# A change to a kernel

A Trainium2 kernel in Tile. Each change is traced through the code before it is run; then its result is given, and at the end why.

## The inputs

From the reference program:

~~~python
D_MODEL = 1024
BATCH = 1
SEQ = 512
DEPTH = 2
CHUNK = 64
Q_BLOCK = 128
HEAD_DIM = 128
N_MIX_HEADS = D_MODEL // HEAD_DIM
MIX_WIDTH = N_MIX_HEADS * HEAD_DIM
A_HEADS = N_MIX_HEADS // 2
B_HEADS = N_MIX_HEADS - A_HEADS
C_HEADS = N_MIX_HEADS // 2
D_HEADS = N_MIX_HEADS - C_HEADS
A_HALF = HEAD_DIM // 2
A_W = A_HEADS * HEAD_DIM
B_W = B_HEADS * HEAD_DIM
C_W = C_HEADS * HEAD_DIM
D_W = D_HEADS * HEAD_DIM
CONV_W = 4
ROPE_THETA = 10000.0
RMS_EPS = 1e-6
PLE_DIM = 256
N_GROUPS = 4
EXPERTS_PER_GROUP = 4
N_EXPERTS = N_GROUPS * EXPERTS_PER_GROUP
TOP_K_IN_GROUP = 2
EXPERT_FF = D_MODEL // 2
EVEN_SPLITS = (A_W, A_W, A_W, B_W, B_W, B_W, B_W, B_HEADS, B_HEADS)
ODD_SPLITS = (C_W, C_W, C_W, C_W, C_HEADS, C_HEADS, D_W, D_W, D_W, D_HEADS)
EVEN_IN = sum(EVEN_SPLITS)
ODD_IN = sum(ODD_SPLITS)
kernel_name = 'hybrid_chunk_causal_trunk'
_first_inputs = setup_inputs
_narrow_inputs = setup_inputs
~~~

The reference program's inputs, by name, type and shape:

~~~text
x: float32 [1, 512, 1024]
p: float32 [2, 1, 512, 256]
norm_mix: float32 [2, 1024]
norm_ffn: float32 [2, 1024]
norm_final: float32 [1024]
ab_w_in: float32 [1, 1024, 3592]
ab_w_out: float32 [1, 1024, 1024]
a_lam_q1: float32 [1, 64]
a_lam_k1: float32 [1, 64]
a_lam_q2: float32 [1, 64]
a_lam_k2: float32 [1, 64]
a_subln: float32 [1, 128]
b_conv: float32 [1, 4, 1024]
b_igate_bias: float32 [1, 4]
b_fgate_bias: float32 [1, 4]
b_norm: float32 [1, 128]
cd_w_in: float32 [1, 1024, 3596]
cd_w_out: float32 [1, 1024, 1024]
c_conv: float32 [1, 4, 1536]
c_a_log: float32 [1, 4]
c_dt_bias: float32 [1, 4]
c_norm: float32 [1, 128]
d_fgate_bias: float32 [1, 4]
moe_w_group: float32 [2, 1024, 4]
moe_b_group: float32 [2, 4]
moe_w_router: float32 [2, 1024, 16]
moe_b_router: float32 [2, 16]
moe_w_gate: float32 [2, 16, 1024, 512]
moe_w_up: float32 [2, 16, 1024, 512]
moe_w_down: float32 [2, 16, 512, 1024]
ple_w_gate: float32 [2, 1024, 1024]
ple_w_proj: float32 [2, 256, 1024]
~~~

## The kernel

This version passes the check below. Parts that the changes do not touch are left out, as marked.

~~~python
import math
from contextlib import ExitStack
import concourse.bass as bass
import concourse.tile as tile
from concourse import mybir
from concourse._compat import with_exitstack
F32 = mybir.dt.float32
F32R = mybir.dt.float32r
BF = mybir.dt.bfloat16
I32 = mybir.dt.int32
AF = mybir.ActivationFunctionType
OP = mybir.AluOpType
AX = mybir.AxisListType
S = 512
DM = 1024
T = 4
KD = 8
NH = 4
HD = 128
NE = 16
FF = 512
EPS = 1e-6
NEG = -1e30
NX = 7
C_ID, C_IOTA, C_I16, C_E128, C_ONE, C_PIDX, C_GLOB = 0, 128, 256, 272, 288, 289, 296
C_MT, C_CH, C_LT, C_SEL, C_LOAD = 296, 424, 552, 680, 392
C_MN, C_COS, C_SIN, C_EVEN = 688, 1200, 1712, 1536
C_BAND, C_MP, C_MS, C_ODD, C_END = 2224, 3120, 3248, 1152, 3376
P_SUB, P_BN, P_CN, P_CB, P_CC, P_GE, P_GO, P_GN, P_END = 0, 1, 2, 3, 35, 83, 86, 89, 105
LAST = 0
EARLY, AFTER = 4, 4
RINGS = (1, 1, 1, 1, 0, 0, 0, 2, 2, 2, 3, 2, 2, 2)
HB, XB, SB = 2, 2, 1
RAW, SPLIT, LOW, MORE = 3, 4, 4, 6
PRE = 1
MS = {mybir.EngineType.PE, mybir.EngineType.DVE, mybir.EngineType.Activation}
ALL = [mybir.EngineType.PE, mybir.EngineType.DVE, mybir.EngineType.Activation, mybir.EngineType.Pool, mybir.EngineType.SP]
SG = 3
HS = 2, 1, 1, 1
PLE = """pj 0 0;pg;pj 0 1;pj 0 2;pj 0 3;pg;pj 1 0;pj 1 1;pj 1 2;y 0;load 1;pg;pj 1 3;T 0;pg;y 1;
gate 0 0;T 1;ts 0 0;y 2;act 0 0;gate 0 1 0 6;T 2;gate 0 1 6 8;ts 0 1;y 3;load 2;tt 0 0;act 0 1;gate 0 2 0 6;T 3;gate 0 2 6 8;ts 0 2;tt 0 1;act 0 2;gate 0 3;pg;pg;pg;pg;
gate 1 0;ts 0 3;tt 0 2;act 0 3;gate 1 1;ts 1 0;tt 0 3;act 1 0;gate 1 2;ts 1 1;tt 1 0;act 1 1;gate 1 3;ts 1 2;tt 1 1;act 1 2;ts 1 3;tt 1 2;act 1 3;tt 1 3"""
DOWN = [(f, nh) for f in range(4) for nh in range(2)], [(f, nh) for nh in range(2) for f in range(4)]
XE, XK = 5, 3
RAWA = (0, 1, 2, 0, 1, 2, 0, 1)
RB = {"v": 4, "w": 8, "c0": 10, "c1": 10}
ODD_ORDER = ["C0", "C1", "V", "D0", "C2", "D1", "C3", ("C0", "C1"), "D2", ("D0", "C2"), "D3", ("D1", "C3"), ("D2", "D3")]
EVEN_OUT = [(0, 1, 2, 3), (4, 5, 6, 7)]
def _head(name):
    return int(name[1]) + (NH if name[0] == "D" else 0)
def _outs(heads):
    return [("out", nh, heads[i], heads[i + 1]) for nh in range(2) for i in range(0, len(heads), 2)]
def _layer_units(layer):
    if layer == 0:
# ... lines 55 to 60 left out
        for heads in EVEN_OUT:
            u += _outs(heads)
    else:
        u = [("gates", 1)]
        for o in ODD_ORDER:
            if o == "V":
                u += [("T", 8, k) for k in range(4)]
            elif isinstance(o, tuple):
                u += _outs([_head(n) for n in o])
            else:
                u += [("F", i, int(o[1])) for i in ((0, 1, 2, 3) if o[0] == "C" else (6, 7))]
    if len(u) % 2:
        u += [("pad",)]
    for e in range(NE + 1):
        u += [(m, e, k) if e < NE else ("pad",) for m in ("gate", "up") for k in range(4)]
        u += [("down", e - 1, k) if e else ("pad",) for k in range(4)]
    u += [("pp", 0), ("p", layer), ("pp", 1)]
    for nh in range(2):
        u += [("pg", nh, k) for k in range(4)]
    return u + [("pad",)]
UNITS = _layer_units(0) + _layer_units(1)
PADS = [0]
for c in range(len(UNITS) // 2):
    PADS.append(PADS[-1] + (UNITS[2 * c] == UNITS[2 * c + 1] == ("pad",)))
FIRST = [[i for i, u in enumerate(UNITS) if u == ("gate", 0, 0)][l] // 2 for l in range(2)]
@with_exitstack
def tile_hybrid_trunk(ctx, tc, x, wst, gains, small, lam, rwt, cst, out, stop=None):
    nc = tc.nc
    def pool_(name, bufs, **k):
        return tc.tile_pool(name=name, bufs=bufs, reuse_waits="tile", **k)
    const = ctx.enter_context(pool_("const", 1))
    st = ctx.enter_context(pool_("st", 2))
    dram = ctx.enter_context(tc.tile_pool(name="dram", bufs=1, space=bass.MemoryType.DRAM))
# ... lines 94 to 99 left out
    h = const.tile([128, T, DM], F32, name="h")
    sm = const.tile([128, P_END], F32, name="sm")
    cs = const.tile([128, C_GLOB], F32, name="cs")
    ident = cs[:, C_ID:C_ID + 128]
    iota = cs[:, C_IOTA:C_IOTA + 128]
    epsc = const.tile([128, 1], F32, name="epsc")
    nc.vector.memset(epsc, EPS)
    onesb = const.tile([128, 128], BF, name="onesb")
    nc.vector.memset(onesb, 1.0)
    identb = const.tile([128, 128], BF, name="identb")
    maskc = const.tile([128, 128], BF, name="maskc")
    maskq = const.tile([128, 128], BF, name="maskq")
    ltri = const.tile([128, 128], BF, name="ltri")
    sel = const.tile([36, NH], F32R, name="sel")
    oner = const.tile([128, 1], F32R, name="oner")
    class W:
        psum = turned = None
        banks = {}
        ring = ""
        pos = 0
        next = 0
        loaded = {}
        more = None
# ... lines 123 to 128 left out
    def transposed(cx):
        xtp = cx.enter_context(pool_("xt", 1))
        xt[:] = [xtp.tile([128, KD, S], F32R, name="xt" + i) for i in "hl"]
    def banks(cx, **n):
        W.psum = cx.enter_context(pool_("psum", 1, space=bass.MemoryType.PSUM))
        W.banks = n
        W.ring = "w"
    def pm(shape):
        return W.psum.tile(shape, F32, name="m", bufs=W.banks["m"])
    def pw(shape):
        n = W.ring if W.ring in W.banks else "w"
        return W.psum.tile(shape, F32, name=n, bufs=W.banks[n])
    def gain_bc(i, eng=None):
        g = gp.tile([128, DM], F32, name="gbc")
        (eng or nc.sync).dma_start(out=g, in_=gains[i:i + 1, :].to_broadcast([128, DM]))
        return g
    def load(src, eng=None, pool=None, c=None):
        ring = pool or rawp
        if W.rings and not pool:
            ring = W.rings[RINGS[(c - W.base - PADS[c]) % len(RINGS)]]
        r = ring.tile([128, 2, 1024], F32, name="raw")
        (eng or nc.sync).dma_start(out=r, in_=src)
        return r
    def split(src, a=None, place=None):
        hi, lo = place or [wp.tile([128, 1024], F32R, name=n) for n in ("whi", "wlo")]
        if place:
            src = src.rearrange("p (k c) -> p k c", c=hi.shape[2])
        nc.scalar.copy(hi, src)
        nc.vector.tensor_sub(lo, src, hi.bitcast(F32))
        if a:
            return (hi.rearrange("p (a b) -> p a b", a=a), lo.rearrange("p (a b) -> p a b", a=a))
        return hi, lo
    def ahead(eng=None, pool=None):
        c = W.next
        if 2 * c >= len(UNITS):
            return
        W.loaded[c] = load(wst[c], eng, pool, c)
        W.next += 1
    def load_x(t):
        nc.sync.dma_start(out=h[:, t, :], in_=x[t * 128:(t + 1) * 128, :])
# ... lines 169 to 176 left out
    nc.vector.tensor_copy(oner, cs[:, C_ONE:C_ONE + 1])
    def unit(kind, a=None, place=None):
        while UNITS[W.pos][0] == "pad":
            W.pos += 1
        assert UNITS[W.pos][0] == kind, (UNITS[W.pos], kind)
        c, half = divmod(W.pos, 2)
        if c not in W.loaded:
            W.next = c
            ahead()
        W.pos += 1
        return split(W.loaded[c][:, half, :], a, place=place)
    def mm3(ps, l, r, start, stop):
        mm(ps, l[0], r[0], start=start, stop=False)
        mm(ps, l[0], r[1], start=False, stop=False)
        mm(ps, l[1], r[0], start=False, stop=stop)
    def norm_scale(t, xn, r):
        ss = st.tile([128, 2], F32, name="nss", bufs=4)
        act(xn, h[:, t, :], AF.Square, accum_out=ss[:, 0:1])
        act(ss[:, 1:2], ss[:, 0:1], AF.Ln, bias=epsc, scale=1.0 / DM)
        act(r, ss[:, 1:2], AF.Exp, scale=-0.5)
    def norm_tile(t, gbc, xn):
        r = st.tile([128, 1], F32, name="nsr", bufs=4)
        norm_scale(t, xn, r)
        stt(xn, h[:, t, :], r, gbc, op0=OP.mult, op1=OP.mult)
        return xn
    def to_T(src, t, *halves):
        for half in halves or range(2):
            ps = pw([128, 4, 128])
            for d in range(4):
                k = 4 * half + d
                nc.tensor.transpose(ps[:, d, :], src[:, k * 128:(k + 1) * 128], ident)
            o = (slice(None), slice(4 * half, 4 * half + 4), slice(t * 128, (t + 1) * 128))
            nc.scalar.copy(xt[0][o], ps)
            last = nc.vector.tensor_sub(xt[1][o], ps, xt[0][o].bitcast(F32))
        return last
    def proj_f(w, parts=1):
        ps = pm([128, S])
        for i in range(parts):
            c = slice(i * S // parts, (i + 1) * S // parts)
            for k in range(KD):
                mm3(ps[:, c], (w[0][:, k, :], w[1][:, k, :]), (xt[0][:, k, c], xt[1][:, k, c]), k == 0, k == KD - 1)
        return ps
    def proj_t(emit):
        ps = [pm([128, 512]) for _ in range(T)]
        for i in range(4):
            w = unit("T", 2)
            for t in range(T):
                c = slice(t * 128, (t + 1) * 128)
                for j in range(2):
                    k = 2 * i + j
                    mm3(ps[t], (xt[0][:, k, c], xt[1][:, k, c]), (w[0][:, j, :], w[1][:, j, :]), k == 0, k == 7)
        for t in range(T):
            emit(t, ps[t])
    def values(v):
        def emit(t, ps):
            for n in range(NH):
                nc.scalar.copy(v[n][:, t, :HD], ps[:, n * 128:(n + 1) * 128])
        proj_t(emit)
    def conv_silu(tmp, ps, wcol, o, scale=1.0):
        acc = tmp()
        act(acc, ps, AF.Copy, scale=sm[:, wcol + 3:wcol + 4])
        for j in range(1, 4):
            stt(acc[:, j:], ps[:, :S - j], sm[:, wcol + 3 - j:wcol + 4 - j], acc[:, j:], op0=OP.mult, op1=OP.add)
        e = tmp()
        nc.gpsimd.tensor_scalar(e, acc, -80.0, None, op0=OP.max)
        act(e, e, AF.Exp, scale=-1.0)
        act(e, e, AF.Ln, bias=1.0)
        act(e, e, AF.Exp, scale=-1.0)
        stt(o, acc, scale, e, op0=OP.mult, op1=OP.mult)
    def rows_split(r, rows):
        nc.vector.memset(r.bitcast(F32), 0.0)
        nc.scalar.copy(r[0:4, :], rows)
        nc.vector.tensor_sub(r[32:36, :], rows, r[0:4, :].bitcast(F32))
    def bcast(rows, n):
        ps = pw([128, S])
        mm(ps, sel[:, n:n + 1].to_broadcast([36, 128]), rows, start=True, stop=True)
        return ps
    def log_sigmoid_rows(r4, ps, r0, bias):
        f, a = r4(), r4()
        ts(f, ps[r0:r0 + 4, :], bias, None, op0=OP.add)
        ts(a, f, -1.0, None, op0=OP.mult)
        tt(a, a, f, op=OP.max)
        act(a, a, AF.Exp, scale=-1.0)
        act(a, a, AF.Ln, bias=1.0)
        stt(f, f, 0.0, a, op0=OP.min, op1=OP.subtract)
        return f, a
    def cols_of(c, rows):
        ps = pw([128, T, NH])
        for t in range(T):
            nc.tensor.transpose(ps[:, t, :], rows[:, t * 128:(t + 1) * 128], ident[:4, :4])
        nc.vector.tensor_copy(c, ps)
    def mean_ln(tmp, src, scale):
        sq, hi, lo = tmp(), tmp(F32R), tmp(F32R)
        act(sq, src, AF.Square)
        nc.scalar.copy(hi, sq)
        tt(lo, sq, hi.bitcast(F32), op=OP.subtract)
        ps = pw([128, S])
        one = oner.to_broadcast([128, 128])
        mm(ps, one, hi, start=True, stop=False)
        mm(ps, one, lo, start=False, stop=True)
        l = tmp()
        act(l, ps, AF.Ln, bias=epsc, scale=scale)
        return l
    def out_proj(mix):
        m = len(mix)
        for nh in range(2):
            w = [unit("out", 2) for _ in range(m // 2)]
            for t in range(T):
                c = slice(t * 128, (t + 1) * 128)
                ps = pm([128, 512])
                for j in range(m):
                    x_, w_ = mix[j], w[j // 2]
                    mm3(ps, (x_[0][:, c], x_[1][:, c]), (w_[0][:, j % 2, :], w_[1][:, j % 2, :]), j == 0, j == m - 1)
                r = slice(nh * 512, (nh + 1) * 512)
                tt(h[:, t, r], h[:, t, r], ps, op=OP.add)
    def softmax_block(p, ps, n):
        nm = st.tile([128, 4], F32, name="nm", bufs=6)
        nc.vector.reduce_max(nm[:, 0:1], ps[:, :n], axis=AX.X)
        ts(nm[:, 1:2], nm[:, 0:1], -1.0, None, op0=OP.mult)
        act(p[:, :n], ps[:, :n], AF.Exp, bias=nm[:, 1:2], accum_out=nm[:, 2:3])
        nc.vector.reciprocal(nm[:, 3:4], nm[:, 2:3])
        return p, nm[:, 3:4]
    def put_T(wt, p, i):
        ps = pw([128, 4, 128])
        for j in range(i + 1):
            nc.tensor.transpose(ps[:, j, :], p[:, j * 128:(j + 1) * 128], ident)
        nc.scalar.copy(wt[:, :i + 1, i * 128:(i + 1) * 128], ps[:, :i + 1, :])
    def put_Tj(wt, p, i):
        ps = pw([128, 4, 128])
        for j in range(i + 1):
            nc.tensor.transpose(ps[:, j, :], p[:, j * 128:(j + 1) * 128], ident)
        for j in range(i + 1):
            nc.scalar.copy(wt[j][:, i * 128:(i + 1) * 128], ps[:, j, :])
    def pv(v, wt):
        o = pw([128, S])
        for j in range(T):
            w = wt[j] if isinstance(wt, list) else wt[:, j]
            mm(o[:, j * 128:], v[:, j, :HD], w[:, j * 128:], start=(j == 0), stop=(j == T - 1))
        return o
    yrow = dram.tile([(NE + NX) * 128, DM], F32, name="yrow")
    xrow = dram.tile([S, DM], F32, name="xrow")
    def norm_T(xn, g):
        for t in range(T):
            last = to_T(norm_tile(t, g, xn()), t)
        return last
    def masks(pool):
        c2 = pool.tile([128, C_LOAD], F32, name="c2", bufs=1)
        nc.sync.dma_start(out=c2, in_=cst[:, C_MT:C_MT + C_LOAD])
        nc.vector.tensor_copy(maskq, c2[:, 0:128])
        nc.vector.tensor_copy(maskc, c2[:, 128:256])
        nc.vector.tensor_copy(ltri, c2[:, 256:384])
        nc.vector.tensor_copy(sel, c2[:36, 384:384 + NH])
    def finish(pool, src, bufs=7):
        hi = pool.tile([128, S], F32R, name="mixh", bufs=bufs)
        lo = pool.tile([128, S], F32R, name="mixl", bufs=bufs)
        nc.scalar.copy(hi, src)
        nc.vector.tensor_sub(lo, src, hi.bitcast(F32))
        return hi, lo
    banks(ctx, m=4, w=4)
    def even_mixer():
        with ExitStack() as cx:
            transposed(cx)
            with pool_("np", 4) as np_:
                turned = norm_T(lambda: np_.tile([128, DM], F32, name="xn"), gain)
# ... lines 341 to 343 left out
            tmp = lambda d=F32: mp.tile([128, S], d, name="tmp", bufs=8)
            ce = mp.tile([128, C_EVEN], F32, name="ce", bufs=1)
# ... lines 346 to 349 left out
            acol = mp.tile([128, T, NH], F32, name="acol", bufs=1)
            ecol = mp.tile([128, T, NH], F32, name="ecol", bufs=1)
            mrs = mp.tile([36, S], F32R, name="mrs", bufs=1)
            lmb = st.tile([128, 4], F32, name="lmb", bufs=1)
            sgain = st.tile([128, 1], F32, name="sgain", bufs=1)
            nlam = lmb[:, 2:3]
            lm = mp.tile([128, 4, 64], F32, name="lm", bufs=1)
            nc.sync.dma_start(out=lm, in_=lam[None].to_broadcast([128, 4, 64]))
            lmt = mp.tile([128, 2, 64], F32, name="lmt", bufs=1)
# ... lines 359 to 366 left out
            va = [mp.tile([128, T, HD + 1], F32, name="v", bufs=6) for _ in range(NH)]
# ... lines 368 to 390 left out
            def rotated():
                qk = mp.tile([128, 2, S], F32, name="qk")
                for i in range(2):
                    ps = proj_f(unit("F", 8))
                    act(qk[:, i, :], ps, AF.Copy, scale=0.125 if i == 0 else 1.0)
                sw = mp.tile([128, 2, S], F32, name="sw", bufs=1)
                for q in range(4):
                    nc.gpsimd.dma_start(out=sw[q * 32:(q + 1) * 32], in_=qk[(q ^ 1) * 32:(q ^ 1) * 32 + 32])
                nc.gpsimd.tensor_tensor(sw, sw, sinb, op=OP.mult)
                tt(qk, qk, cosb, op=OP.mult)
                tt(qk, qk, sw, op=OP.add)
                return qk
            qkn = rotated()
            for n in range(NH):
# ... lines 405 to 407 left out
                wt = mp.tile([128, 4, S], F32, name="wt", bufs=1)
                def logits(i):
                    nk = 128 * (i + 1)
                    pr = []
                    for m in range(2):
                        ps = pw([128, S])
                        r = slice(64 * m, 64 * m + 64)
                        mm(ps[:, :nk], qk[r, 0, i * 128:(i + 1) * 128], qk[r, 1, :nk], start=True, stop=False)
                        mm(ps[:, nk - 128:nk], identb, maskc, start=False, stop=True)
                        pr.append(softmax_block(tmp(), ps, nk))
                    return pr
                nxt = logits(0)
                for i in range(T):
# ... lines 421 to 424 left out
                    c1 = st.tile([128, 1], F32, name="c1", bufs=4)
# ... lines 426 to 434 left out
            vb = [mp.tile([128, T, HD + 1], F32, name="v", bufs=6) for _ in range(NH)]
# ... lines 436 to 438 left out
            og = mp.tile([128, T, 512], F32, name="og", bufs=1)
# ... lines 440 to 444 left out
            def convolved(n):
                qk = mp.tile([128, 2, S], F32, name="qk")
                q, k = qk[:, 0, :], qk[:, 1, :]
                conv_silu(tmp, proj_f(unit("F", 8)), P_CB + 4 * n, q)
                conv_silu(tmp, proj_f(unit("F", 8)), P_CB + 4 * (NH + n), k, HD ** -0.5)
                return q, k
            nxt = convolved(0)
            for n in range(NH):
# ... lines 453 to 458 left out
                at = mp.tile([128, 4, S], F32, name="wt", bufs=1)
# ... lines 460 to 471 left out
                dn = st.tile([128, 2, T], F32, name="dn")
# ... lines 473 to 492 left out
                hi = xp.tile([128, S], F32R, name="mixh", bufs=7)
                lo = xp.tile([128, S], F32R, name="mixl", bufs=7)
# ... lines 495 to 499 left out
    def odd_mixer():
        with ExitStack() as cx:
            xp = cx.enter_context(pool_("xp", 2))
            mp = cx.enter_context(pool_("mp", 2))
            tmp = lambda d=F32: mp.tile([128, S], d, name=W.ring, bufs=RB[W.ring])
            co = mp.tile([128, C_ODD], F32, name="co", bufs=1)
# ... lines 506 to 512 left out
            bcol = mp.tile([128, T, NH], F32, name="bcol", bufs=1)
            betc = mp.tile([128, T, NH], F32, name="betc", bufs=1)
            ktc = mp.tile([128, T, NH], F32, name="ktc", bufs=1)
            brs = mp.tile([36, S], F32R, name="brs", bufs=1)
            crs = mp.tile([36, S], F32R, name="crs", bufs=1)
# ... lines 518 to 520 left out
            ea = st.tile([4, 1], F32, name="ea", bufs=1)
# ... lines 522 to 546 left out
            def mixer_c(o_, n):
# ... lines 548 to 559 left out
                dc = st.tile([128, 2, T], F32, name="dc")
# ... lines 561 to 636 left out
                for c in range(T):
# ... lines 638 to 643 left out
                    if c < T - 1:
                        ps = pw([128, 128])
                        mm(ps, blk(kd, c), blk(u, c), start=True, stop=True)
                        s2 = mp.tile([128, 128], F32, name="state")
# ... lines 648 to 668 left out
                def logits(i):
                    nk = 128 * (i + 1)
                    ps = pw([128, S])
                    mm(ps[:, :nk], q[:, i * 128:nk], k[:, :nk], start=True, stop=False)
                    mm(ps[:, :nk], sel[:, n:n + 1].to_broadcast([36, 128]), crs[:, :nk], start=False, stop=False)
                    mm(ps[:, nk - 128:nk], identb, maskq, start=False, stop=True)
                    return ps
# ... lines 676 to 697 left out
    def moe(cx, low, layer):
        raw = gp.tile([128, KD + 1, 20], F32, name="rw")
# ... lines 700 to 703 left out
        W.more = cx.enter_context(pool_("more", MORE, side="right"))
        kx = low.enter_context(pool_("kx", 1, side="right"))
        cw = kp_.tile([128, 2, T], F32, name="cw")
        rowi = kp_.tile([128, 2, T], I32, name="rowi")
        exi = kp_.tile([1, 8], I32, name="exi")
        exf = kp_.tile([1, 8], F32, name="exf")
        rs = kp_.tile([128, T], F32, name="rs")
        rb = kp_.tile([128, 20], F32, name="rb")
        toki = kp_.tile([128, NE], I32, name="toki")
        tokx = kp_.tile([128, NX], I32, name="tokx")
        slot = kp_.tile([128, 2, T], F32, name="slot")
        wx = kp_.tile([128, 2, 2, T, NX], BF, name="wx")
        W.rings = rawp, lowp, W.more, late
        W.base = FIRST[layer] - PADS[FIRST[layer]]
        stock = [c for c in range(FIRST[layer], FIRST[layer] + len(RINGS) + 6) if UNITS[2 * c] != ("pad",)][:len(RINGS)]
        def fetch(cs_, eng):
            for c in cs_:
                W.loaded[c] = load(wst[c], eng, c=c)
        fetch(stock[:EARLY], nc.gpsimd)
        eh = kx.tile([128, 2, KD, 128], F32R, name="eh")
        el = kx.tile([128, 2, KD, 128], F32R, name="el")
        def split_x(e, src):
            for half in range(2):
                ps = pw([128, 4, 128])
                for d in range(4):
                    k = 4 * half + d
                    nc.tensor.transpose(ps[:, d, :], src[:, k * 128:(k + 1) * 128], ident)
                o = (slice(None), e % 2, slice(4 * half, 4 * half + 4))
                W.turned = nc.scalar.copy(eh[o], ps)
                nc.vector.tensor_sub(el[o], ps, eh[o].bitcast(F32))
        def xpart(e, k):
            return eh[:, e % 2, k, :], el[:, e % 2, k, :]
        def gather(idx):
            xg = kx.tile([128, DM], F32, name="xg", bufs=XB)
            ins = nc.gpsimd.indirect_dma_start(out=xg, out_offset=None, in_=xrow,
                                               in_offset=bass.IndirectOffsetOnAxis(ap=idx, axis=0))
            return xg, ins
        def tokens(at, w, n, wh):
            tp = pw([128, n])
            tt(wh, iota[:, None, None, :].to_broadcast([128, 2, T, 128]),
               at[:, :, :, None].to_broadcast([128, 2, T, 128]), op=OP.is_equal)
            for t in range(T):
                for j in range(2):
                    for m in range(2):
                        mm(tp, wh[:, j, t, :], w[:, j, m, t, :], start=(t + j + m == 0), stop=(t == T - 1 and j + m == 2))
            return tp
        with ExitStack() as rx:
# ... lines 751 to 753 left out
            rw = rp.tile([128, KD, 40], F32R, name="rws")
            nc.vector.tensor_copy(rb, raw[:, KD, :])
            wg = rp.tile([128, KD, 20], F32, name="wg")
# ... lines 757 to 762 left out
            for i in range(2):
                pair = W.more.tile([128, 2, 1024], F32, name="raw")
# ... lines 765 to 767 left out
            rl = rp.tile([40, S], F32, name="rl")
# ... lines 769 to 787 left out
            lg = rp.tile([128, T, 20], F32, name="lg")
# ... lines 789 to 793 left out
            def first_max(v, n, name, one):
                m = rp.tile([128, n], F32, name=name + "m")
                nc.vector.reduce_max(m, v, axis=AX.X)
                b = lambda a: a[:, :, None].to_broadcast([128, n, 4])
                ii = i4.to_broadcast([128, n, 4])
                o = rp.tile([128, n, 4], F32, name=name + "o")
                tt(o, v, b(m), op=OP.is_equal)
                tt(o, o, ii, op=OP.mult)
                f = rp.tile([128, n], F32, name=name + "f")
                nc.vector.tensor_reduce(f, o, axis=AX.X, op=OP.min)
                tt(one, ii, b(f), op=OP.is_equal)
                return m
            oa = rp.tile([128, T, 5, 4], F32, name="oa")
# ... lines 807 to 809 left out
            ev = rp.tile([128, T, 4, 4], F32, name="ev")
            o2 = rp.tile([128, T, 4, 4], F32, name="o2")
# ... lines 812 to 815 left out
            ob = rp.tile([128, T, NE], BF, name="ob")
            ob4 = ob.rearrange("p t (g e) -> p t g e", g=4)
            os_ = rp.tile([128, T, 4, 4], F32, name="os")
            tt(os_, oa[:, :, 1:5, :], o2, op=OP.add)
            tt(ob4, os_, gb, op=OP.mult)
            o12 = rp.tile([128, 2, T, NE], F32, name="o12")
# ... lines 822 to 830 left out
            wb = rp.tile([128, 2, 2, T, NE], BF, name="wb")
# ... lines 832 to 836 left out
            om = rp.tile([128, 2, T, NE], F32, name="om", bufs=3)
            pos = rp.tile([128, 2, T], F32, name="pos")
            tt(om, o12, bj(pp[:, :T, :]), op=OP.mult)
            nc.vector.reduce_sum(pos, om, axis=AX.X)
            listed = nc.vector.tensor_copy(toki, tokens(pos, wb, NE, rp.tile([128, 2, T, 128], BF, name="wh")))
# ... lines 842 to 848 left out
            tot = rp.tile([128, NE], F32, name="tot")
            nc.vector.tensor_copy(tot, pp[:, T, :])
            ext = rp.tile([128, 2, NE], F32, name="ext")
# ... lines 852 to 856 left out
            xe = rp.tile([1, 8, NE], F32, name="xe")
# ... lines 858 to 863 left out
            rb = rp.tile([128, NE], F32, name="rb")
            tt(rb, ext[:, 1, :], ext[:, 0, :], op=OP.subtract)
            ts(rb, rb, 128.0, -128.0, op0=OP.mult, op1=OP.add)
            sums = rp.tile([128, 2, 2, T], F32, name="sums")
            for i, a in enumerate((e128, rb)):
                om = rp.tile([128, 2, T, NE], F32, name="om", bufs=3)
                tt(om, o12, a[:, None, None, :].to_broadcast([128, 2, T, NE]), op=OP.mult)
                nc.vector.reduce_sum(sums[:, i], om, axis=AX.X)
            over = rp.tile([128, 2, T], F32, name="over")
            xloc = rp.tile([128, 2, T], F32, name="xloc")
            rowf = rp.tile([128, 2, T], F32, name="rowf")
# ... lines 875 to 882 left out
            eqx = rp.tile([128, 2, T, NX], F32, name="eqx")
# ... lines 884 to 886 left out
            ge = rp.tile([128, 2, T, NX], F32, name="ge")
# ... lines 888 to 896 left out
            pt = rp.tile([128, T, 4], F32, name="pt")
            m12 = rp.tile([128, 2, T], F32, name="m12")
# ... lines 899 to 903 left out
            ptop = rp.tile([128, T], F32, name="ptop")
            nc.vector.reduce_sum(ptop, pt, axis=AX.X)
            nc.vector.reciprocal(ptop, ptop)
            ee = rp.tile([128, T], F32, name="ee")
            tt(ee, m12[:, 1], m12[:, 0], op=OP.subtract)
            act(ee, ee, AF.Exp)
            er = rp.tile([128, T], F32, name="er")
# ... lines 911 to 914 left out
        with pool_("wk", 2) as wk:
            def rows_of(e, dtype=F32):
                return gp.tile([128, DM], dtype, name="gbc") if e % 2 else wk.tile([128, DM], dtype, name="y", bufs=1)
            def product(g, u, s=None):
                if s is None:
                    s = wk.tile([128, FF], F32, name="sg", bufs=SB)
                act(s, g, AF.Tanh, scale=0.5)
                stt(s, s, 1.0, g, op0=OP.add, op1=OP.mult)
                tt(s, s, u, op=OP.mult)
                return s
            def swiglu(g, u):
                return turned_s(product(g, u))
            def turned_s(s):
                ps = pw([128, 4, 128])
                for f in range(4):
                    nc.tensor.transpose(ps[:, f, :], s[:, f * 128:(f + 1) * 128], ident)
                return ps
            def split_h(ps, place=None):
                hh, hl = place or [wk.tile([128, 4, 128], F32R, name=n, bufs=HB) for n in ("hh", "hl")]
                act(hh, ps, AF.Copy, scale=0.5)
                stt(hl, ps, 0.5, hh.bitcast(F32), op0=OP.mult, op1=OP.subtract)
                return hh, hl
            def swiglu_into(gu, place):
                split_h(swiglu(*gu), place)
            def expert_of(b):
                return nc.sync.value_load(exi[0:1, b:b + 1], min_val=0, max_val=NE - 1)
            def tokens_of(b, parity):
                xgx = rows_of(parity)
                nc.gpsimd.indirect_dma_start(out=xgx, out_offset=None, in_=xrow,
                                             in_offset=bass.IndirectOffsetOnAxis(ap=tokx[:, b:b + 1], axis=0))
                return xgx
            def put_rows(b, y, yp):
                nc.scalar.copy(y[:, 0:512], yp[0])
                nc.vector.tensor_copy(y[:, 512:1024], yp[1])
                nc.gpsimd.dma_start(out=yrow[(NE + b) * 128:(NE + b + 1) * 128, :], in_=y)
            def rare(at, b):
                ex = expert_of(b)
                xgx = tokens_of(b, at + 1)
                def part(c, i, a=None):
                    n = RAWA[2 * c + i] if a else i
                    u = wp.tile([128, 1024], F32, name=("wlo", "whi")[n]) if n < 2 else rows_of(at + 1)
                    src = wst[bass.ds(ex * 6 + (FIRST[layer] + c), 1), :, i, :].rearrange("o p b -> (o p) b")
                    nc.sync.dma_start(out=u, in_=src)
                    return split(u, a)
                split_x(at, xgx)
                gu = []
                for m in range(2):
                    ps = pw([128, FF])
                    for kp in range(4):
                        w = part(2 * m + kp // 2, kp % 2, 2)
                        for j in range(2):
                            k = 2 * kp + j
                            mm3(ps, xpart(at, k), (w[0][:, j, :], w[1][:, j, :]), k == 0, k == 7)
                    gu.append(ps)
                s = product(*gu, rows_of(at + 1)[:, :FF])
                hx = rows_of(at + 1, F32R).rearrange("p (h f c) -> p h f c", h=2, f=4)
                hh, hl = split_h(turned_s(s), (hx[:, 0], hx[:, 1]))
                yp = [pw([128, 512]) for _ in range(2)]
                for f in range(4):
                    w = part(10 + f // 2, f % 2)
                    for nh in range(2):
                        r = slice(nh * 512, (nh + 1) * 512)
                        mm3(yp[nh], (hh[:, f, :], hl[:, f, :]), (w[0][:, r], w[1][:, r]), f == 0, f == 3)
                put_rows(b, rows_of(at + 1), yp)
                if b + 1 < NX:
                    with tc.If(nx > b + 1, preferred_fallthrough_block=True):
                        rare(at, b + 1)
            def down(yp, h_, w, f):
                for nh in range(2):
                    r = slice(nh * 512, (nh + 1) * 512)
                    mm3(yp[nh], (h_[0][:, f, :], h_[1][:, f, :]), (w[0][:, r], w[1][:, r]), f == 0, f == 3)
            def with_block(at, gu, place, last, yp):
                w = unit("down")
                ex = expert_of(0)
                chunks = []
                for c in (0, 1, 2, 3, 10, 11):
                    r = W.more.tile([128, 2, 1024], F32, name="raw")
                    src = wst[bass.ds(ex * 6 + (FIRST[layer] + c), 1)].rearrange("o p u b -> (o p) u b")
                    nc.sync.dma_start(out=r, in_=src)
                    chunks += [r[:, 0, :], r[:, 1, :]]
                split_x(at, tokens_of(0, at))
                swiglu_into(gu, place)
                down(yp, last, w, 0)
                bu = []
                for m in range(2):
                    ps = pw([128, FF])
                    for kp in range(4):
                        w = split(chunks.pop(0), 2)
                        for j in range(2):
                            k = 2 * kp + j
                            mm3(ps, xpart(at, k), (w[0][:, j, :], w[1][:, j, :]), k == 0, k == 7)
                    bu.append(ps)
                with tc.high_priority(offset=40):
                    s = product(*bu)
                down(yp, last, unit("down"), 1)
                with tc.If(nx > 1, preferred_fallthrough_block=True, label="rare%d" % layer):
                    rare(at, 1)
                hx = rows_of(at, F32R).rearrange("p (h f c) -> p h f c", h=2, f=4)
                bh = hx[:, 0], hx[:, 1]
                with tc.high_priority(offset=40):
                    split_h(turned_s(s), bh)
                down(yp, last, unit("down"), 2)
                bp = [pw([128, 512]) for _ in range(2)]
                for f in range(4):
                    down(bp, bh, split(chunks.pop(0)), f)
                put_rows(0, rows_of(at + 1), bp)
                down(yp, last, unit("down"), 3)
            def without_block(at, gu, place, last, yp):
                with tc.high_priority(offset=40):
                    swiglu_into(gu, place)
                for f in range(4):
                    down(yp, last, unit("down"), f)
            nx = nc.values_load(exi[0:1, NX:NX + 1], min_val=0, max_val=NX,
                                skip_runtime_bounds_check_because="1024 places fill at most 7 further blocks")
            hs = None
            for e in range(NE + 1):
                if e == XE - 1:
                    tc.mark_branch_hint_location("more%d" % layer, hint=nx > 0, engines=ALL)
                if e < NE:
                    if e + 2 < NE:
                        xg.append(gather(toki[:, e + 2:e + 3])[0])
                    gu = []
                    for m in ("gate", "up"):
                        ps = pm([128, FF])
                        for kp in range(4):
                            w = pre.pop(0) if pre else unit(m, 2)
                            for j in range(2):
                                k = 2 * kp + j
                                mm3(ps, xpart(e, k), (w[0][:, j, :], w[1][:, j, :]), k == 0, k == 7)
                        gu.append(ps)
                        if m == "gate" and e + 1 < NE:
                            split_x(e + 1, xg[e + 1])
                    if e == 0:
                        wh = wk.tile([128, FF], F32, name="sg", bufs=SB).bitcast(BF)
                        wh = wh.rearrange("p (a t b) -> p a t b", a=2, t=T)
                        nc.vector.tensor_copy(tokx, tokens(slot, wx, NX, wh))
                    if e == XE:
                        hh, hl = [wk.tile([128, 4, 128], F32R, name=n, bufs=HB) for n in ("hh", "hl")]
                    else:
                        with tc.high_priority(offset=40):
                            hh, hl = split_h(swiglu(*gu))
                last, hs = hs, (hh, hl)
                if e == XE:
                    yp = [pm([128, 512]) for _ in range(2)]
                    for _ in range(XK):
                        ahead()
                    at = W.pos
                    with tc.If(nx > 0, preferred_fallthrough_block=True, label="more%d" % layer) as some:
                        tc.mark_branch_hint_location("rare%d" % layer, hint=nx > 1, engines=ALL)
                        with_block(e, gu, hs, last, yp)
                    W.pos = at
                    with some.Else():
                        without_block(e, gu, hs, last, yp)
                elif e:
                    yp = [pm([128, 512]) for _ in range(2)]
                    w = {}
                    for f, nh in DOWN[e == NE]:
                        if f not in w:
                            w[f] = unit("down")
                        r = slice(nh * 512, (nh + 1) * 512)
                        mm3(yp[nh], (last[0][:, f, :], last[1][:, f, :]), (w[f][0][:, r], w[f][1][:, r]), f == 0, f == 3)
                if e:
                    y = rows_of(e - 1)
                    for nh in range(2):
                        r = slice(nh * 512, (nh + 1) * 512)
                        nc.scalar.copy(y[:, r], yp[nh])
                        if e == NE:
                            put = nc.scalar.dma_start(out=yrow[(e - 1) * 128:e * 128, r], in_=y[:, r])
                    if e < NE:
                        put = nc.scalar.dma_start(out=yrow[(e - 1) * 128:e * 128, :], in_=y)
        W.rings = None
        return cw, rowi, put
    def ple(cx, layer, cw, rowi, put):
        mp = cx.enter_context(pool_("pl", 1))
        PLACE = lambda i: W.more if i < 2 else rawp
        tc.keep_in_program_order(nc.scalar.preload_act_table_set("natural_log_exp_and_others"))
        for i in range(2):
            ahead(pool=PLACE(i))
        pj = [W.more.tile([128, 2, 1024], F32, name="raw") for _ in range(2)]
        with tc.issue_after(put.ins):
            for i in range(PRE):
                ahead(nc.scalar, PLACE(2 + i))
        order = ExitStack()
        order.enter_context(tc.manual_schedule(engines=MS))
        w = [unit("pp", 2)]
        pe_ = unit("p", None, [x_[:, :, 3 * 128:] for x_ in xt])
        with tc.issue_after(put.ins):
            w.append(unit("pp", 2))
        pg, gated = [], {}
        def project(nh, t):
            ps = pm([128, 512])
            for j in range(2):
                mm3(ps, (pe_[0][:, 4 * j + t, :], pe_[1][:, 4 * j + t, :]), (w[nh][0][:, j, :], w[nh][1][:, j, :]), j == 0, j == 1)
            nc.scalar.copy(pj[t // 2][:, t % 2, nh * 512:(nh + 1) * 512], ps)
        def rows(t):
            for j in range(2):
                yg = mp.tile([128, DM], F32, name="yg", bufs=5)
                W.got = nc.gpsimd.indirect_dma_start(
                    out=yg, out_offset=None, in_=yrow,
                    in_offset=bass.IndirectOffsetOnAxis(ap=rowi[:, j, t:t + 1], axis=0))
                for i in range(HS[t]):
                    c = slice(i * DM // HS[t], (i + 1) * DM // HS[t])
                    stt(h[:, t, c], yg[:, c], cw[:, j, t:t + 1], h[:, t, c], op0=OP.mult, op1=OP.add)
        def loads(n):
            with tc.issue_after(W.got.ins):
                for _ in range(n):
                    ahead(nc.gpsimd, rawp)
        def gate(nh, t, k0=0, k1=KD):
            if k0 == 0:
                gated[nh, t] = pm([128, 512])
            ps = gated[nh, t]
            c = slice(t * 128, (t + 1) * 128)
            for k in range(k0, k1):
                wk = pg[4 * nh + k // 2]
                mm3(ps, (xt[0][:, k, c], xt[1][:, k, c]), (wk[0][:, k % 2, :], wk[1][:, k % 2, :]), k == 0, k == 7)
        def clip(nh, t):
            ps, s = gated[nh, t], mp.tile([128, 512], F32, name="sg", bufs=SG)
            ts(s, ps, -80.0, None, op0=OP.max)
            gated[nh, t] = s
        def sigm(nh, t):
            s = gated[nh, t]
            act(s, s, AF.Exp, scale=-1.0)
            act(s, s, AF.Ln, bias=1.0)
            act(s, s, AF.Exp, scale=-1.0)
        def put_h(nh, t):
            s, r = gated.pop((nh, t)), slice(nh * 512, (nh + 1) * 512)
            tt(s, s, pj[t // 2][:, t % 2, r], op=OP.mult)
            tt(h[:, t, r], h[:, t, r], s, op=OP.add)
# ... lines 1143 to 1163 left out
        last = W.got
# ... lines 1165 to 1167 left out
        xn = lambda: mp.tile([128, DM], F32, name="yg", bufs=5)
# ... lines 1169 to 1173 left out
    def finish_h():
        for t in range(T):
            nc.sync.dma_start(out=out[t * 128:(t + 1) * 128, :], in_=h[:, t, :])
    def layer(i, cx):
        with ExitStack() as wx:
            with ExitStack() as low:
                r = moe(wx, low, i)
            transposed(cx)
            ple(wx, i, *r)
# ... lines 1183 to 1229 left out
    for layer in range(2):
# ... lines 1231 to 1286 left out
_NAMES = ["x", "wst", "gains", "small", "lam", "rwt", "cst"]
def kernel(**inputs):
# ... lines 1289 to 1296 left out
    for name in _NAMES:
        a = _np.ascontiguousarray(packed[name])
        arrays[f"in_{name}_dram"] = a
        args.append(nc.dram_tensor(f"in_{name}_dram", a.shape, _mybir.dt.from_np(a.dtype), kind="ExternalInput").ap())
    args.append(nc.dram_tensor("out_0_dram", (S, DM), F32, kind="ExternalOutput").ap())
# ... lines 1302 to 1306 left out
~~~

## The check

Each version is built for the chip and then run in the instruction-level simulator with its race detector on. The run must end, and the outputs must be finite and agree with the reference within bounds. A version can fail by a data race, a semaphore race, a deadlock, NaN or inf, wrong values, a read of memory that it has not written, or a refusal by the build. The simulator fills memory that was never written with NaN and refuses most reads of bytes that still belong to an earlier tile. Tile gives a tile its slot at its first write; tiles of one tag take their slots in the order in which the code first writes them, while other ready work may be reordered; a deadlock over slots is found when the kernel is built.

## Change 1, to the kernel above

~~~diff
--- before.py
+++ after.py
@@ -41,7 +41,7 @@
 gate 0 0;T 1;ts 0 0;y 2;act 0 0;gate 0 1 0 6;T 2;gate 0 1 6 8;ts 0 1;y 3;load 2;tt 0 0;act 0 1;gate 0 2 0 6;T 3;gate 0 2 6 8;ts 0 2;tt 0 1;act 0 2;gate 0 3;pg;pg;pg;pg;
 gate 1 0;ts 0 3;tt 0 2;act 0 3;gate 1 1;ts 1 0;tt 0 3;act 1 0;gate 1 2;ts 1 1;tt 1 0;act 1 1;gate 1 3;ts 1 2;tt 1 1;act 1 2;ts 1 3;tt 1 2;act 1 3;tt 1 3"""
 DOWN = [(f, nh) for f in range(4) for nh in range(2)], [(f, nh) for nh in range(2) for f in range(4)]
-XE, XK = 5, 3
+XE, XK = 5, 2
 RAWA = (0, 1, 2, 0, 1, 2, 0, 1)
 RB = {"v": 4, "w": 8, "c0": 10, "c1": 10}
 ODD_ORDER = ["C0", "C1", "V", "D0", "C2", "D1", "C3", ("C0", "C1"), "D2", ("D0", "C2"), "D3", ("D1", "C3"), ("D2", "D3")]
@@ -983,8 +983,12 @@
                 for nh in range(2):
                     r = slice(nh * 512, (nh + 1) * 512)
                     mm3(yp[nh], (h_[0][:, f, :], h_[1][:, f, :]), (w[0][:, r], w[1][:, r]), f == 0, f == 3)
-            def with_block(at, gu, place, last, yp):
-                w = unit("down")
+            def put_y(e, yp, y):
+                for nh in range(2):
+                    r = slice(nh * 512, (nh + 1) * 512)
+                    nc.scalar.copy(y[:, r], yp[nh])
+                nc.scalar.dma_start(out=yrow[e * 128:(e + 1) * 128, :], in_=y)
+            def with_block(at, xgx, gu, place, last, yp):
                 ex = expert_of(0)
                 chunks = []
                 for c in (0, 1, 2, 3, 10, 11):
@@ -992,96 +996,100 @@
                     src = wst[bass.ds(ex * 6 + (FIRST[layer] + c), 1)].rearrange("o p u b -> (o p) u b")
                     nc.sync.dma_start(out=r, in_=src)
                     chunks += [r[:, 0, :], r[:, 1, :]]
-                split_x(at, tokens_of(0, at))
-                swiglu_into(gu, place)
-                down(yp, last, w, 0)
-                bu = []
-                for m in range(2):
+                def half():
                     ps = pw([128, FF])
                     for kp in range(4):
                         w = split(chunks.pop(0), 2)
                         for j in range(2):
                             k = 2 * kp + j
                             mm3(ps, xpart(at, k), (w[0][:, j, :], w[1][:, j, :]), k == 0, k == 7)
-                    bu.append(ps)
-                with tc.high_priority(offset=40):
-                    s = product(*bu)
-                down(yp, last, unit("down"), 1)
+                    return ps
                 with tc.If(nx > 1, preferred_fallthrough_block=True, label="rare%d" % layer):
                     rare(at, 1)
-                hx = rows_of(at, F32R).rearrange("p (h f c) -> p h f c", h=2, f=4)
+                split_x(at, xgx)
+                bu = [half()]
+                swiglu_into(gu, place)
+                bu.append(half())
+                hx = rows_of(at + 1, F32R).rearrange("p (h f c) -> p h f c", h=2, f=4)
                 bh = hx[:, 0], hx[:, 1]
                 with tc.high_priority(offset=40):
-                    split_h(turned_s(s), bh)
-                down(yp, last, unit("down"), 2)
+                    swiglu_into(bu, bh)
+                for f in range(2, 4):
+                    down(yp, last, unit("down"), f)
+                put_y(at - 1, yp, xgx)
                 bp = [pw([128, 512]) for _ in range(2)]
                 for f in range(4):
                     down(bp, bh, split(chunks.pop(0)), f)
                 put_rows(0, rows_of(at + 1), bp)
-                down(yp, last, unit("down"), 3)
             def without_block(at, gu, place, last, yp):
                 with tc.high_priority(offset=40):
                     swiglu_into(gu, place)
-                for f in range(4):
+                for f in range(2, 4):
                     down(yp, last, unit("down"), f)
+                put_y(at - 1, yp, rows_of(at - 1))
             nx = nc.values_load(exi[0:1, NX:NX + 1], min_val=0, max_val=NX,
                                 skip_runtime_bounds_check_because="1024 places fill at most 7 further blocks")
             hs = None
-            for e in range(NE + 1):
-                if e == XE - 1:
-                    tc.mark_branch_hint_location("more%d" % layer, hint=nx > 0, engines=ALL)
-                if e < NE:
-                    if e + 2 < NE:
-                        xg.append(gather(toki[:, e + 2:e + 3])[0])
-                    gu = []
-                    for m in ("gate", "up"):
-                        ps = pm([128, FF])
-                        for kp in range(4):
-                            w = pre.pop(0) if pre else unit(m, 2)
-                            for j in range(2):
-                                k = 2 * kp + j
-                                mm3(ps, xpart(e, k), (w[0][:, j, :], w[1][:, j, :]), k == 0, k == 7)
-                        gu.append(ps)
-                        if m == "gate" and e + 1 < NE:
-                            split_x(e + 1, xg[e + 1])
-                    if e == 0:
-                        wh = wk.tile([128, FF], F32, name="sg", bufs=SB).bitcast(BF)
-                        wh = wh.rearrange("p (a t b) -> p a t b", a=2, t=T)
-                        nc.vector.tensor_copy(tokx, tokens(slot, wx, NX, wh))
+            with tc.manual_schedule(engines={mybir.EngineType.SP}):
+                for e in range(NE + 1):
+                    if e == XE - 1:
+                        tc.mark_branch_hint_location("more%d" % layer, hint=nx > 0, engines=ALL)
+                    if e < NE:
+                        if e == XE:
+                            xgx = tokens_of(0, e)
+                        if e + 2 < NE:
+                            xg.append(gather(toki[:, e + 2:e + 3])[0])
+                        gu = []
+                        for m in ("gate", "up"):
+                            ps = pm([128, FF])
+                            for kp in range(4):
+                                w = pre.pop(0) if pre else unit(m, 2)
+                                for j in range(2):
+                                    k = 2 * kp + j
+                                    mm3(ps, xpart(e, k), (w[0][:, j, :], w[1][:, j, :]), k == 0, k == 7)
+                            gu.append(ps)
+                            if m == "gate" and e + 1 < NE:
+                                split_x(e + 1, xg[e + 1])
+                        if e == 0:
+                            wh = wk.tile([128, FF], F32, name="sg", bufs=SB).bitcast(BF)
+                            wh = wh.rearrange("p (a t b) -> p a t b", a=2, t=T)
+                            nc.vector.tensor_copy(tokx, tokens(slot, wx, NX, wh))
+                        if e == XE:
+                            hh, hl = [wk.tile([128, 4, 128], F32R, name=n, bufs=HB) for n in ("hh", "hl")]
+                        else:
+                            with tc.high_priority(offset=40):
+                                hh, hl = split_h(swiglu(*gu))
+                    last, hs = hs, (hh, hl)
                     if e == XE:
-                        hh, hl = [wk.tile([128, 4, 128], F32R, name=n, bufs=HB) for n in ("hh", "hl")]
-                    else:
-                        with tc.high_priority(offset=40):
-                            hh, hl = split_h(swiglu(*gu))
-                last, hs = hs, (hh, hl)
-                if e == XE:
-                    yp = [pm([128, 512]) for _ in range(2)]
-                    for _ in range(XK):
-                        ahead()
-                    at = W.pos
-                    with tc.If(nx > 0, preferred_fallthrough_block=True, label="more%d" % layer) as some:
-                        tc.mark_branch_hint_location("rare%d" % layer, hint=nx > 1, engines=ALL)
-                        with_block(e, gu, hs, last, yp)
-                    W.pos = at
-                    with some.Else():
-                        without_block(e, gu, hs, last, yp)
-                elif e:
-                    yp = [pm([128, 512]) for _ in range(2)]
-                    w = {}
-                    for f, nh in DOWN[e == NE]:
-                        if f not in w:
-                            w[f] = unit("down")
-                        r = slice(nh * 512, (nh + 1) * 512)
-                        mm3(yp[nh], (last[0][:, f, :], last[1][:, f, :]), (w[f][0][:, r], w[f][1][:, r]), f == 0, f == 3)
-                if e:
-                    y = rows_of(e - 1)
-                    for nh in range(2):
-                        r = slice(nh * 512, (nh + 1) * 512)
-                        nc.scalar.copy(y[:, r], yp[nh])
-                        if e == NE:
-                            put = nc.scalar.dma_start(out=yrow[(e - 1) * 128:e * 128, r], in_=y[:, r])
-                    if e < NE:
-                        put = nc.scalar.dma_start(out=yrow[(e - 1) * 128:e * 128, :], in_=y)
+                        yp = [pm([128, 512]) for _ in range(2)]
+                        for f in range(2):
+                            down(yp, last, unit("down"), f)
+                        for _ in range(XK):
+                            ahead()
+                        at = W.pos
+                        with tc.If(nx > 0, preferred_fallthrough_block=True, label="more%d" % layer) as some:
+                            tc.mark_branch_hint_location("rare%d" % layer, hint=nx > 1, engines=ALL)
+                            with_block(e, xgx, gu, hs, last, yp)
+                        W.pos = at
+                        with some.Else():
+                            without_block(e, gu, hs, last, yp)
+                    elif e:
+                        yp = [pm([128, 512]) for _ in range(2)]
+                        w = {}
+                        for f, nh in DOWN[e == NE]:
+                            if f not in w:
+                                w[f] = unit("down")
+                            r = slice(nh * 512, (nh + 1) * 512)
+                            mm3(yp[nh], (last[0][:, f, :], last[1][:, f, :]), (w[f][0][:, r], w[f][1][:, r]), f == 0, f == 3)
+                    if e and e != XE:
+                        y = rows_of(e - 1)
+                        for nh in range(2):
+                            r = slice(nh * 512, (nh + 1) * 512)
+                            nc.scalar.copy(y[:, r], yp[nh])
+                            if e == NE:
+                                put = nc.scalar.dma_start(out=yrow[(e - 1) * 128:e * 128, r], in_=y[:, r])
+                        if e < NE:
+                            nc.scalar.dma_start(out=yrow[(e - 1) * 128:e * 128, :], in_=y)
         W.rings = None
         return cw, rowi, put
     def ple(cx, layer, cw, rowi, put):
~~~

### Trace

1. The diff, in order.
 - `XE, XK = 5, 2`: one explicit `ahead()` call fewer ahead of the branch.
 - New `put_y`: two ScalarE copies of `yp` into `y`, then a DMA on the scalar queue to 128 rows of `yrow`.
 - `with_block`: takes `xgx`, drops its first `unit("down")`; `rare` moves ahead of `split_x`; `half()` is placed around `swiglu_into`; `hx` moves from `rows_of(at)` to `rows_of(at + 1)`; down parts 2 and 3 only; calls `put_y`.
 - `without_block`: down parts 2 and 3, then `put_y` with `rows_of(at - 1)`.
 - The expert loop goes under `tc.manual_schedule(engines={mybir.EngineType.SP})`. At e = 5 it gathers `xgx` before the gate matmuls and issues down parts 0 and 1 before the branch. The shared tail skips e = XE, and `put` is set only at e = NE.

2. Is the load count still right? Each expert has 12 units, six chunks: gate two, up two, down two. With the first expert's gate at relative chunk 0, e = 5 uses 30–33 for gate and up and 34, 35 for down. Formerly three `ahead()` calls fetched 34, 35, 36. Now `down(yp, last, unit("down"), f)` with f = 0 and 1 consumes both halves of 34; `W.next = c` then `ahead()` leaves `W.next` at 35, and `range(XK)` fetches 35 and 36. The same three are resident at the `If`. `at = W.pos` is the first half of 35; each branch takes two units, so `W.pos = at` lets both end at 36. At e = 6 gate finds 36 loaded and `W.next = c` restarts at 37. The indices close.

3. Do the ring slots hold? Chunks 4 and 5 of the first expert are both pads, so two are subtracted: 34, 35, 36 become 32, 33, 34, modulo 14 equal to 4, 5, 6, and `RINGS` gives 0 there, `rawp`. `W.more` serves 7, 8, 9, 11, 12, 13; its last turn, 21–27, belongs to experts 3 and 4, whose units precede e = 5. Thus the six loads of `with_block` meet six slots (`MORE` is 6) whose readers are earlier in the code. The next `W.more` tile, relative 35, is requested after the branch.

4. Can SP order create a cycle? SP now issues loads and `value_load` in program order. For the loads, a cycle needs one waiting for a slot whose last reader depends on a later SP instruction. The first e = 5 load is relative 28, `lowp`, whose turn before was 14–17, consumed in experts 2 and 3. The middle case is step 3. At the end, down of expert 15 comes under e = 16, `("down", e - 1, k)`, and its loads also follow their slots' readers. In the branch: `expert_of`, six loads, then `rare`'s own loads into `wp` or `rows_of(at + 1)`, each after the reads that free the buffer. Code order itself satisfies every wait, so no cycle is visible. How the builder treats an `If` under that context is not in the printed lines.

5. Is the early gather legal when nx is 0? It now runs on both paths: `xgx = tokens_of(0, e)` with `tokx[:, 0:1]`. `tokx` is written at e = 0 by `nc.vector.tensor_copy(tokx, tokens(slot, wx, NX, wh))`, all NX columns. `tokens` begins with `start=(t + j + m == 0)`, so an unfilled place is a sum of zero products, index 0, inside `xrow`. The values come through `wx`, whose filling is left out, but the same columns feed the passing branch. The index is neither unwritten nor wild.

6. Which buffer is `xgx`, and who reuses it? `rows_of(5)` is odd, so `gbc`. Before it, `rows_of(3)` at e = 4 took `gbc`, released by its DMA to `yrow`; after it, `rows_of(5)` at e = 6 does. The bufs of `gp` are left out, but even one slot suffices: nothing between needs `gbc`, since `hx` now uses `rows_of(at + 1)` and `rare` uses `rows_of(at + 1)` throughout. Had `hx` stayed on `rows_of(at)`, a live `xgx` would share its tag. In `with_block`, `split_x(at, xgx)` reads it by transposes before `put_y(at - 1, yp, xgx)` overwrites it; that write-after-read is on a tracked tile.

7. Does tag "y", bufs 1, jam? In `rare`: tokens, raw parts, `s`, `hx`, output row, each dead before the next is first written, since `turned_s(s)` precedes the write into `hx`. After `rare`: `hx` is written in `swiglu_into(bu, bh)`, read by `down(bp, bh, ...)`, then `put_rows(0, rows_of(at + 1), bp)` takes the slot after those matmuls. `put_y` between them uses `gbc`. In the Else path `rows_of(4)` takes "y" with no other holder. No cycle.

8. Does `rare` clobber anything by moving up? It writes `eh[:, 1]` and `el[:, 1]` through `split_x(at, xgx)` with its own local `xgx`. Expert 5's gate and up read that half before the branch; expert 6 sits in half 0. The later main `split_x` rewrites half 1 before `half()` reads it. Block 0's rows are thus its own.

9. PSUM. `m` has four banks: gate, up and two `yp`. `yp` now opens before the branch with f = 0, `start` True, and closes inside with f = 3. The Trainium skill says `first_mm` clears bits over its own bank and quadrants; matmuls of `rare` and `half` use "w" banks, so f = 2 and 3 add to the partial sums. "w" holds at most `bu[0]`, a turned tile and `bu[1]` together, then one turned tile and two `bp`; four suffice. Each of `product`'s instructions has at most one PSUM tensor input: `s` is SBUF, `g` or `u` PSUM. Two-PSUM reads do not arise.

10. Values and completeness. `half()` pops four pieces for gate, four for up, and four remain for `down(bp, bh, split(chunks.pop(0)), f)`. `sg` (SB = 1) is used by `gu`, then `bu`, in order. `hh`, `hl` of expert 5 are written by `swiglu_into(gu, place)` in both branches; `last`, expert 4's pair, is the other of HB = 2. `put_y(at - 1, ...)` fills rows 4·128 to 5·128, exactly what the skipped tail wrote. `put` is bound at e = 16, nh = 1, before `return cw, rowi, put`.

11. New DMAs in branches read SBUF and write a DRAM tile tracked like `put_rows`' `yrow` write; the scalar queue is legal for a plain copy. The later gather from `yrow` depends on that tile.

12. Weighing: no fault followed from any step. The riskiest new access is the overwrite of `xgx` by `put_y`, closed by `split_x(at, xgx)` standing earlier on the same tracked tile; the remaining doubt is the SP order around the `If`, for which code order is a feasible schedule. The forecast is that the version builds and agrees with the reference.

Verdict before the run: it passes the check (chance of passing: 77 in 100).

### Result

The version passed the check. It also gave the right result on a Trainium2 chip.

## Why change 1 passed

A near version deadlocked:

~~~text
DeadlockException: Deadlock detected!
Tile m_3748 (needed by I-3753, InstMatmult from kernel.py::189) is waiting for a slot of tag 'm' (without tag= or offset=, a tile's tag is its name) of pool 'psum' (bufs=4); all of that tag's slots are held by m_3562, m_3621, m_3668, m_3669.
If the tiles on a line above must be live at the same time, raise bufs= for their tag or give some of them another tag.
  line 1312, in kernel: with _tile.TileContext(nc) as tc:
~~~

From that version to this one (the hunks that bear on the fault; 4 others are left out):

~~~diff
--- before.py
+++ after.py
@@ -999,5 +998,5 @@
                     chunks += [r[:, 0, :], r[:, 1, :]]
                 def half():
-                    ps = pm([128, FF])
+                    ps = pw([128, FF])
                     for kp in range(4):
                         w = split(chunks.pop(0), 2)
~~~

The tag `m` is the place that could most easily have broken. At e = 5 four `m` tiles are alive when the `If` opens: gate and up in `gu`, and the two `yp` tiles. `banks(ctx, m=4, w=4)` gives that tag exactly four slots. Both branches still need all four: `with_block` and `without_block` each call `swiglu_into(gu, place)` and `down(yp, last, ...)`. No slot can therefore come free inside the first branch.

The line that keeps it right is `ps = pw([128, FF])` in `half()`, which takes a bank of tag `w`. There at most `bu[0]`, one turned tile and `bu[1]` are alive together, and later one turned tile and the two `bp`.

The near version had `ps = pm([128, FF])` there. Its message has `m_3748` waiting for tag `m`, with `m_3562, m_3621, m_3668, m_3669` holding all four slots: likely gate, up and the `yp` pair, with `m_3748` likely the first `half()`. Where its `swiglu_into(gu, place)` stood is not printed; gate and up were, on this reading, still held. The rule is read from the code and agrees with the message. The kernel before the change allocated `bu` with `pw`, which protected it there.

The trace in hindsight. Step 9 decided it: it counts gate, up and two `yp` in the four `m` banks and puts `half` in "w". It does not say that gate and up, written before the `If`, stay held after `with_block` has read them, so the reason is partial.

The "relative 35" of step 3 and the "relative 28" of step 4 are counted after the two pads are subtracted, as are the 21–27 and 14–17 beside them. In the count of step 2 they are chunks 37 and 30, so both steps are true, though "relative" changes its meaning.

The pass settles the doubt over SP order around the `If`, where step 4 left the builder's handling open. Step 5 rested on the left-out filling of `wx`; step 6 did not need the left-out bufs of `gp`, since it argues that one slot suffices.

To carry over. When a block inside one branch allocates a tile, count the slots of its tag with every tile that was written before the `If` and is used inside it counted as held until the `If` ends, even where this branch has already used it.
